# A change to a kernel

A Trainium2 kernel in raw Bass. Each change is traced through the code before it is run; then its result is given, and at the end why.

## The inputs

From the reference program:

~~~python
D_MODEL = 2048
BATCH = 1
SEQ = 256
DEPTH = 2
PLE_DIM = 256
D_FF = 4 * D_MODEL
NORM_EPS = 1e-6
ROPE_THETA = 500000.0
ROPE_FRACTION = 4
QBLK = 128
A_WIDTH = D_MODEL // 2
A_DV = 128
A_HEADS = A_WIDTH // A_DV
A_DC = A_DV // 2
A_IN = 3 * A_WIDTH
DIFF_SUBLN_EPS = 1e-5
B_WIDTH = D_MODEL // 2
B_HEAD = 64
B_HEADS = B_WIDTH // B_HEAD
DECAY_LORA = max(32, int(round(1.8 * D_MODEL ** 0.5 / 32)) * 32)
AAA_LORA = max(32, int(round(1.8 * D_MODEL ** 0.5 / 32)) * 32)
GATE_LORA = max(32, int(round(0.6 * D_MODEL ** 0.8 / 32)) * 32)
B_IN = 3 * B_WIDTH + DECAY_LORA + AAA_LORA + GATE_LORA
LNX_EPS = 64e-5
AB_IN = A_IN + B_IN
C_HEADS = 16
C_HEAD_DIM = D_MODEL // C_HEADS
C_KV_HEADS = 4
C_REP = C_HEADS // C_KV_HEADS
C_WIDTH = C_HEADS * C_HEAD_DIM
IDX_HEADS = 16
IDX_DIM = 64
TOPK_MAX = 256
LN_EPS = 1e-6
C_IN = C_WIDTH + 2 * C_KV_HEADS * C_HEAD_DIM + IDX_HEADS * IDX_DIM + IDX_DIM + IDX_HEADS
kernel_name = 'hybrid_diffattn_rwkv7_dsa_block'
~~~

The reference program's inputs, by name, type and shape:

~~~text
x: float32 [1, 256, 2048]
p: float32 [2, 1, 256, 256]
positions: int32 [1, 256]
mix_pre_g: float32 [2, 2048]
mix_post_g: float32 [2, 2048]
mlp_pre_g: float32 [2, 2048]
mlp_post_g: float32 [2, 2048]
w_mlp_up: float32 [2, 2048, 8192]
w_mlp_down: float32 [2, 8192, 2048]
w_ple_proj: float32 [2, 256, 2048]
w_ple_gate: float32 [2, 2048, 2048]
ple_post_g: float32 [2, 2048]
ab_w_in: float32 [1, 2048, 6592]
ab_w_out: float32 [1, 2048, 2048]
diff_lq1: float32 [1, 64]
diff_lk1: float32 [1, 64]
diff_lq2: float32 [1, 64]
diff_lk2: float32 [1, 64]
diff_subln_g: float32 [1, 128]
rwkv_mu: float32 [1, 3520]
rwkv_w0: float32 [1, 1024]
rwkv_w2: float32 [1, 96, 1024]
rwkv_a0: float32 [1, 1024]
rwkv_a2: float32 [1, 96, 1024]
rwkv_g2: float32 [1, 256, 1024]
rwkv_k_k: float32 [1, 1024]
rwkv_k_a: float32 [1, 1024]
rwkv_r_k: float32 [1, 16, 64]
rwkv_lnx_g: float32 [1, 1024]
rwkv_lnx_b: float32 [1, 1024]
c_w_in: float32 [1, 2048, 4176]
c_w_out: float32 [1, 2048, 2048]
idx_k_g: float32 [1, 64]
idx_k_b: float32 [1, 64]
~~~

## The kernel

This version passes the check below. Parts that the changes do not touch are left out, as marked.

~~~python
from contextlib import ExitStack, contextmanager
import math
import numpy as np
import concourse.bass as bass
from concourse import mybir
F32 = mybir.dt.float32
F32R = mybir.dt.float32r
BF16 = mybir.dt.bfloat16
I32 = mybir.dt.int32
ALU = mybir.AluOpType
ACT = mybir.ActivationFunctionType
AX = mybir.AxisListType
P = 128
T = 256
TT = T // P
D = 2048
# ... lines 17 to 36 left out
W = 512
# ... lines 38 to 42 left out
    for st in plan:
# ... lines 44 to 51 left out
        self.eng, self.sem, self.n, self.extra = eng, sem, 0, 0
# ... lines 53 to 63 left out
def build(nc, A, plan=FULL):
# ... lines 65 to 67 left out
    def sem(name):
        if name not in sems:
            sems[name] = ctx.enter_context(nc.semaphore(name))
        return sems[name]
# ... lines 72 to 100 left out
    st2 = at("st2", [P, 8], F32, 119.6875)
    rstd_m = at("rstd_m", [P, TT], F32, 119.71875)
    rstd_h = at("rstd_h", [P, TT], F32, 119.75)
    lam = at("lam", [P, 4], F32, 119.78125)
    first_half = at("first_half", [P, 6], F32, 119.8125)
    m = at("m", [P, TT, D], F32, 120)
    gpost = at("gpost", [P, D], F32, 136)
    hid = at("hid", [P, 2, TT, W], F32, 144)
    hTh = at("hTh", [P, KT, T], F32R, 152)
    hTl = at("hTl", [P, KT, T], F32R, 168)
    wple = at("wple", [P, 2, D], F32, 184)
    pT = at("pT", [P, 2, T], F32, 200)
    pin = at("pin", [P, TT, PLE], F32, 202)
    gate = at("gate", [P, TT, W], F32, 144)
    za = at("za", [P, TT, A_IN], F32, 120)
    zb = at("zb", [P, TT, B_IN], F32, 144)
    zprev = at("zprev", [P, 2, TT, W], F32, 171.5)
    mu = at("mu", [P, 2, W], F32, 179.5)
    qkT = at("qkT", [P, 2, T], F32, 183.5)
    sm = at("sm", [P, 2, 3 * P], F32, 185.5)
    pe_ = at("pe_", [P, 2, 3 * P], F32, 188.5)
    at_ = at("at_", [P, 3 * P], F32, 191.5)
    atT = at("atT", [P, 3, P], F32, 193)
    cau3 = at("cau3", [P, 3 * P], F32, 194.5)
    rt = at("rt", [P, 4, 64], F32, 196)
    lqk = at("lqk", [P, 4, A_DC], F32, 197)
    mx = at("mx", [P, 4, 4], F32, 198)
    subg = at("subg", [P, A_DV], F32, 118.5)
    r16 = at("r16", [P, 16], F32, 118.4375)
    asq = at("asq", [P, TT, AW], F32, 64)
    posi = at("posi", [P, TT], I32, 144)
    posf = at("posf", [P, TT], F32, 144.125)
    freq = at("freq", [P, 24], F32, 144.25)
    angle = at("angle", [P, 96], F32, 144.5)
    lw = at("lw", [P, TT, BW], F32, 183.5)
    av = at("av", [P, TT, BW], F32, 191.5)
    gv = [at(f"gv{tt}", [P, BW], F32, (179.5, 199.5)[tt]) for tt in range(TT)]
    kkv = at("kkv", [P, TT, BW], F32, 171.5)
    kk0 = za[:, :, AW:3 * AW].rearrange("p t (f c) -> p t f c", f=2)[:, :, :, 0:W]
    p_kk = at("p_kk", [P, BW], F32, 199.5)
    kk_sq = at("kk_sq", [P, BW], F32, 199.5)
    w2 = at("w2", [P, BW], F32, 48)
    a2 = at("a2", [P, BW], F32, 52)
    g2 = at("g2", [P, 2, BW], F32, 56)
    p_ka = at("p_ka", [P, BW], F32, 72)
    p_rk = at("p_rk", [P, BW], F32, 76)
    lnx_g = at("lnx_g", [P, BW], F32, 48)
    lnx_b = at("lnx_b", [P, BW], F32, 52)
    rkr = at("rkr", [P, TT, BW], F32, 56)
    loraT = at("loraT", [P, 4, T], F32, 203.5)
    ex1 = at("ex1", [P, TT, BW], F32, 80)
    ex2 = at("ex2", [P, TT, BW], F32, 88)
    bon = at("bon", [P, TT, B_HEADS], F32, 118)
    nrm = at("nrm", [P, TT, B_HEADS], F32, 118.125)
    WL = at("WL", [P, 8, 4], F32, 118.25)
    XT = [[at(f"{n}T{tt}", [P, 8, P], F32, (80 + 4 * i, (124, 128, 136, 140)[i])[tt])
           for i, n in enumerate(("A", "B", "K", "R"))] for tt in range(TT)]
    tmp_set = [[at(f"{n}{s}", [P, 4, P], F32, 96 + 2 * i + 8 * s) for i, n in
                enumerate(("MT", "Ti", "Y1"))] for s in range(2)]
    NT = at("NT", [P, 16, P], F32, 16)
    PT = at("PT", [P, 16, P], F32, 24)
    QT = at("QT", [P, 16, P], F32, 32)
    TTi = at("TTi", [P, 16, P], F32, 40)
    Xs = at("Xs", [P, BW], F32, 183.5)
    Us = at("Us", [P, BW], F32, 187.5)
    ST = at("ST", [P, 8, P], F32, 203.5)
    GAIN = {"ab_in": 0, "c_in": 1, "mlp0": 2, "mlp1": 3}
    def w_chunks(w, Q):
        v = w.rearrange("(Q q k p) n -> Q q p k n", q=4, k=4, p=P)
        return [v[Q, q] for q in range(4)]
    order = []
    for st_ in plan:
        order += {"ab": ["ab_in", "ab_out"], "c": ["c_in", "c_out"]}.get(st_, [st_])
    width = lambda st: C_W if st == "c_in" else W
    nxt = {a: (order[i + 1] if i + 1 < len(order) else None) for i, a in enumerate(order)}
    prv = {a: (order[i - 1] if i else None) for i, a in enumerate(order)}
    read_out = {"ab_in": ("ev_ab_in", 1, 12), "ab_out": ("m_out", 1, 3), "c_in": ("ev_c_in", 1, 8),
                "c_out": ("m_out", 1, 3), "mlp0": ("ev_dn", 1, 15), "mlp1": ("ev_dn", 1, 15),
                "ple0": ("ev_ple", 1, 3), "ple1": ("ev_ple", 1, 3)}
    updates = lambda st: st != order[0] and not st.endswith("_out")
# ... lines 181 to 187 stand in the diff
    for kind in ("xT", "xT_hi", "xT_lo"):
        counts[kind] = lambda st: 8
    for kind in ("sq_done", "hT", "hT_hi", "hT_lo", "ev_up", "ev_dn"):
        counts[kind] = lambda st: 16 if st.startswith("mlp") else 0
    for kind, n_ in (("gated", 4), ("emb", 4), ("ev_ple", 4), ("ple_in", 32), ("pT_mm", 1), ("pT", 1)):
        counts[kind] = lambda st, n_=n_: n_ if st.startswith("ple") else 0
    def mark(kind, st, v):
        before = order[:order.index(st)] if st in order else order
        return sem(kind), sum(counts[kind](a) for a in before) + v
    landed = [sem(f"landed{q}") for q in range(4)]
    hi_ready, lo_ready = sem("hi_ready"), sem("lo_ready")
    mm_used = sem("mm_used")
    def load_slab(sp, s, w, col, n, first=False):
        for q in range(4):
            if not first:
                sp.wait_ge(lo_ready, 4 * s - 3 + q)
            sp.dma_start(raw[:, q, :, 0:n], w[q][:, :, bass.ds(col, n)]).then_inc(landed[q], 16)
    def split_hi(act, s, q, n=W, fresh=False):
        act.wait_ge(landed[q], 16 * (s + 1))
        if not fresh:
            act.wait_ge(mm_used, 4 * s + q - 1)
        act.activation(whi[:, q % 2, :, 0:n], raw[:, q, :, 0:n], ACT.Copy).then_inc(hi_ready, 1)
    def split_lo(dve, s, q, n=W):
        dve.wait_ge(hi_ready, 4 * s + q + 1)
        dve.tensor_tensor(wlo[:, q % 2, :, 0:n], raw[:, q, :, 0:n], whi[:, q % 2, :, 0:n].bitcast(F32),
                          ALU.subtract).then_inc(lo_ready, 1)
    def mm_slab(pe, s, par_, n=W, free=None, before=None, lhs=(uTh, uTl)):
        if free:
            pe.wait_ge(*free)
        for q in range(4):
            if before:
                before(q)
            pe.wait_ge(lo_ready, 4 * s + q + 1)
            for k in range(4):
                for tt in range(TT):
                    o = bank[2 * par_ + tt][:, 0:n]
                    xh = lhs[0][:, 4 * q + k, tt * P:(tt + 1) * P]
                    xl = lhs[1][:, 4 * q + k, tt * P:(tt + 1) * P]
                    hi, lo = whi[:, q % 2, k, 0:n], wlo[:, q % 2, k, 0:n]
                    pe.matmul(o, xh, hi, start=(q == 0 and k == 0), stop=False)
                    pe.matmul(o, xh, lo, start=False, stop=False)
                    last = pe.matmul(o, xl, hi, start=False, stop=(q == 3 and k == 3))
            last.then_inc(mm_used, 1)
    def T_pe(pe, st, src, ready, b):
        for pr in range(2):
            g = 2 * b + pr
            if g >= 4:
                pe.wait_ge(*mark("xT_lo", st, g - 3))
            if g == 3 and st == order[0]:
                pe.wait_ge(sem("gpre_ready"), 1)
            if g == 3 and st.startswith("ple"):
                pe.wait_ge(*mark("pT", st, 1))
            for kk in range(2):
                for tt in range(TT):
                    if pr == 0 and kk == 0:
                        pe.wait_ge(*ready(tt, b))
                    c = (2 * pr + kk) * P
                    last = pe.transpose(bank[4 + g % 4][:, (2 * kk + tt) * P:(2 * kk + tt + 1) * P],
                                        src(tt, b)[:, c:c + P], ident[:])
            last.then_inc(sem("xT"), 1)
    def T_act(act, st, b, gain=None):
        for pr in range(2):
            g = 2 * b + pr
            act.wait_ge(*mark("xT", st, g + 1))
            for kk in range(2):
                k = 2 * g + kk
                sc = 1.0 if gain is None else gpre[:, gain, k:k + 1]
                last = act.activation(uTh[:, k, :], bank[4 + g % 4][:, kk * T:(kk + 1) * T], ACT.Copy, scale=sc)
            last.then_inc(sem("xT_hi"), 1)
    def T_dve(dve, st, b, gain=None):
        for pr in range(2):
            g = 2 * b + pr
            dve.wait_ge(*mark("xT_hi", st, g + 1))
            for kk in range(2):
                k = 2 * g + kk
                x = bank[4 + g % 4][:, kk * T:(kk + 1) * T]
                if gain is None:
                    last = dve.tensor_tensor(uTl[:, k, :], x, uTh[:, k, :].bitcast(F32), ALU.subtract)
                else:
                    last = dve.scalar_tensor_tensor(out=uTl[:, k, :], in0=x, scalar=gpre[:, gain, k:k + 1],
                                                    in1=uTh[:, k, :].bitcast(F32), op0=ALU.mult,
                                                    op1=ALU.subtract)
            last.then_inc(sem("xT_lo"), 1)
    def pe_first(pe, st, s, par_, src, ready, n=W, free=None):
        T_pe(pe, st, src, ready, 0)
        def before(q):
            for b in {0: (1,), 1: (), 2: (2, 3), 3: ()}[q] if st == "ab_out" else (q + 1,) if q < 3 else ():
                T_pe(pe, st, src, ready, b)
            pe.wait_ge(*mark("xT_lo", st, 2 * q + 2))
        mm_slab(pe, s, par_, n, free, before)
    def act_first(act, st, s, n, gain, squares=None):
        for b in range(4):
            if squares and st != order[0]:
                squares(b)
            T_act(act, st, b, gain)
            if b == 0 and st == order[0]:
                split_hi(act, s, 1, n, True)
            if squares and st == order[0]:
                squares(b)
            if b >= 2:
                split_hi(act, s, b, n)
    last_junk = [None]
    def square(act, x, total, signal, i, prev=None):
        prev = prev or last_junk[0]
        if prev:
            act.wait_ge(*prev)
        last_junk[0] = (signal, i)
        return act.activation(junk[:], x, ACT.Square, accum_out=total).then_inc(signal, 1)
    def h_src(tt, b):
        return h[:, tt, b * W:(b + 1) * W]
    def h_squares(act, st):
        def squares(b):
            for tt in range(TT):
# ... lines 301 to 309 stand in the diff
        link(dve.tensor_scalar(y.bitcast(I32), x.bitcast(I32), 1, None, ALU.logical_shift_right))
        link(dve.tensor_scalar(y.bitcast(I32), y.bitcast(I32), -1.0, float(0x5F3759DF), ALU.mult, ALU.add))
        for i in range(3):
            link(dve.tensor_tensor(t, y, y, ALU.mult))
            link(dve.scalar_tensor_tensor(out=t, in0=t, scalar=-0.5, in1=x, op0=ALU.mult, op1=ALU.mult))
            last = dve.scalar_tensor_tensor(out=y if i < 2 else x, in0=t, scalar=1.5, in1=y, op0=ALU.add,
                                            op1=ALU.mult)
            if i < 2:
                link(last)
        return last
    def rstd_from(dve, link, src, out_, n, eps):
        link(dve.tensor_reduce(out_, src, AX.X, ALU.add))
        link(dve.tensor_scalar(out_, out_, 1.0 / n, eps, ALU.mult, ALU.add))
        return rsqrt(dve, link, out_)
    def h_update(dve, link, st, prev, b):
        if b == 0:
# ... lines 326 to 356 stand in the diff
            h_update(dve, link, st, prev, 0)
            h_update(dve, link, st, prev, 1)
        T_dve(dve, st, 0, gain)
        split_lo(dve, s, 1, n)
        T_dve(dve, st, 1, gain)
        for b in (2, 3):
            T_dve(dve, st, b, gain)
            split_lo(dve, s, b, n)
        if gain is not None:
            dve.wait_ge(*mark("h_sq", st, 8))
            rstd_from(dve, link, hss[:], rstd_h[:], D, NORM_EPS).then_inc(sem("rstd"), 1)
    def prologue(fn, eng, st):
        if st == order[0]:
            fn(eng, base[st], 0, width(st), *((True,) if fn is split_hi else ()))
        elif prv[st].endswith("_in"):
            for q in range(2):
                fn(eng, base[st], q, width(st))
    def free_of(st, i):
        if i >= 2:
            return mark(read_out[st][0], st, read_out[st][1] * (i - 1))
        if prv[st] is None:
            return None
        name, by, v = read_out[prv[st]]
        return mark(name, prv[st], by * (v + i))
    N_CONSTS = 7
    HALF_A, HALF_C = A_DC // 8, C_HD // 8
    chain = sem("pool_chain")
    def pool_setup(pool):
        n = [0]
        def link(ins):
            ins.then_inc(chain, 1)
            n[0] += 1
            pool.wait_ge(chain, n[0])
        def keep(ap, pattern, cm, base_, op=ALU.is_ge, fill=0.0):
            return pool.affine_select(out=ap, in_=ap, compare_op=op, fill=fill, base=base_, pattern=pattern,
                                      channel_multiplier=cm)
        link(pool.memset(ident[:], 0.0))
        keep(ident[:], [[-1, P]], 1, 0, ALU.not_equal, 1.0).then_inc(sem("consts"), 1)
        link(pool.memset(m_su[:], 1.0))
        v = m_su[:].rearrange("p (j c) -> p j c", c=CH)
        link(keep(v, [[-CH, 2], [0, CH]], 1, 0))
        keep(v, [[CH, 2], [1, CH]], -1, -1).then_inc(sem("consts"), 1)
        link(pool.memset(m_ui[:], 1.0))
        v = m_ui[:].rearrange("p (j c) -> p j c", c=CH)
        link(keep(v, [[-CH, 2], [0, CH]], 1, 0))
        keep(v, [[CH, 2], [1, CH]], -1, 0).then_inc(sem("consts"), 1)
        link(pool.memset(m_l1[:], 0.0))
        v = m_l1[:].rearrange("p (j c) -> p j c", c=2)[:, :, 1:2]
        keep(v, [[-2, P // 2], [0, 1]], 1, 0, ALU.not_equal, 1.0).then_inc(sem("consts"), 1)
        link(pool.memset(m_lvt[:], 0.0))
        for i in range(6):
            b = 1 << i
            v = m_lvt[:, i, :].rearrange("p (j c) -> p j c", c=2 * b)[:, :, 0:b]
            link(pool.memset(v, 1.0))
            link(keep(v, [[-2 * b, P // (2 * b)], [0, b]], 1, -b))
            link(keep(v, [[2 * b, P // (2 * b)], [0, b]], -1, 2 * b - 1))
        pool.memset(st2[:, 6:7], 0.0).then_inc(sem("consts"), 1)
        link(pool.memset(causal[:], 0.0))
        keep(causal[:, P:T], [[-1, P]], 1, 0, ALU.is_ge, NEG).then_inc(sem("consts"), 1)
        pool.memset(st2[:, 7:8], 0.0).then_inc(sem("consts"), 1)
        for half, f0 in ((HALF_A, 0), (HALF_C, HALF_A)):
            for j in range(half):
                v = np.float32(THETA) ** (-(np.float32(j) * np.float32(2.0) / np.float32(2 * half)))
                pool.memset(freq[:, f0 + j:f0 + j + 1], float(np.float32(v))).then_inc(sem("freqs"), 1)
        with nc.allow_non_contiguous_dma(reason="256 positions"):
            pool.dma_start(posi[:], A["positions"][0].rearrange("(t p) -> p t", p=P)).then_inc(sem("pos_in"), 16)
    def act_setup(act):
        act.wait_ge(sem("gpre_T"), 1)
        act.activation(gpre[:], bank[7][:, 0:4 * KT], ACT.Copy).then_inc(sem("gpre_ready"), 1)
        act.wait_ge(sem("gpre_ready"), 1)
    def dve_setup(dve, link):
        dve.wait_ge(sem("gpre_ready"), 1)
    def step(fn, eng, s, st, nn, done, n=None, mid=None, skip=False, last=False):
        n = n or width(st)
        if not skip:
            fn(eng, s, 2, n)
            fn(eng, s, 3, n)
        if mid:
            mid()
        if nn:
# ... lines 437 to 443 left out
    def next_width(st):
        return width(nxt[st]) if nxt[st] and not st.endswith("_in") else None
# ... lines 446 to 465 left out
    def mlp_pe(pe, l, Q):
        st = f"mlp{l}"
# ... lines 468 to 472 left out
        if first:
            pe_first(pe, st, s, par_(0), h_src, h_ready(st), W, free_of(st, 0))
# ... lines 475 to 490 left out
    def mlp_act(act, l, Q):
        st = f"mlp{l}"
        first = isinstance(Q, int) and Q == 0
        final = isinstance(Q, int) and Q == 3
        for r in range(8):
# ... lines 496 to 506 left out
            def squares():
                act.wait_ge(*mark("ev_dn", f"mlp{l}", 4 * Q + j + 1))
                for tt in range(TT):
                    square(act, m[:, tt, j * W:(j + 1) * W], ssq[:, tt, j:j + 1], *mark("m_sq", st, 2 * j + tt + 1))
# ... lines 511 to 515 left out
        st = f"mlp{l}"
# ... lines 517 to 534 left out
    def ple_pe(pe, l):
        st = f"ple{l}"
# ... lines 537 to 544 left out
        for j in range(4):
            s = base[st] + j
            if j == 0:
                pe_first(pe, st, s, s % 2, h_src, h_ready(st), W, free_of(st, 0))
# ... lines 549 to 556 left out
    def ple_act(act, l):
        st = f"ple{l}"
# ... lines 559 to 561 left out
        for j in range(4):
            s = base[st] + j
            def sigmoid():
# ... lines 565 to 569 left out
                for tt in range(TT):
                    square(act, m[:, tt, j * W:(j + 1) * W], ssq[:, tt, j:j + 1], *mark("m_sq", st, 2 * j + tt + 1))
            step(split_hi, act, s, st, W if j < 3 else next_width(st), sigmoid, skip=(j == 0), last=(j == 3))
    def ple_dve(dve, link, l):
        st = f"ple{l}"
# ... lines 575 to 585 left out
    def out_act(act, st):
# ... lines 587 to 589 left out
        for j in range(4):
            s = base[st] + j
            def keep():
# ... lines 593 to 595 left out
                for tt in range(TT):
                    square(act, bank[2 * (s % 2) + tt][:], ssq[:, tt, j:j + 1], *mark("m_sq", st, 2 * j + tt + 1))
                for tt in range(TT):
                    last = act.activation(m[:, tt, j * W:(j + 1) * W], bank[2 * (s % 2) + tt][:], ACT.Copy)
                last.then_inc(sem("m_out"), 1)
# ... lines 601 to 621 left out
    def tr_pe(pe, name, groups, banks, first_waits=()):
        for w in first_waits:
            pe.wait_ge(*w)
        for g, items in enumerate(groups):
            if g >= len(banks):
                o = g - len(banks)
                pe.wait_ge(sem(f"{name}_out{o % 2}"), o // 2 + 1)
            for i, x in enumerate(items):
# ... lines 630 to 632 left out
    def tr_out(eng, name, outs, banks, me):
        for g, (o, rows, c0, c1) in enumerate(outs):
            if g % 2 == me:
# ... lines 636 to 638 left out
                ins.then_inc(sem(f"{name}_out{me}"), 1)
    def tr_all(eng, name, n):
        for me in range(2):
            if (n + 1 - me) // 2:
                eng.wait_ge(sem(f"{name}_out{me}"), (n + 1 - me) // 2)
# ... lines 644 to 652 left out
        for tt in range(TT):
# ... lines 654 to 665 left out
        link(dve.scalar_tensor_tensor(out=kq, in0=ang, scalar=-1.0, in1=ang, op0=ALU.mult, op1=ALU.max))
# ... lines 667 to 686 left out
    def ab_in_pe(pe):
        st, b = "ab_in", base["ab_in"]
        ev = sem("ev_ab_in")
        for i, (_, _, n) in enumerate(ab_slabs):
            if i == 0:
                pe_first(pe, st, b, b % 2, h_src, h_ready(st), W, free_of(st, 0))
# ... lines 693 to 708 left out
    def ab_in_act(act):
        st, b = "ab_in", base["ab_in"]
        prologue(split_hi, act, st)
        act_first(act, st, b, W, GAIN[st], h_squares(act, st))
        for i, (dst, col, n) in enumerate(ab_slabs):
# ... lines 714 to 750 left out
    def ab_in_pool(pool):
        for i, n in enumerate(("diff_lq1", "diff_lk1", "diff_lq2", "diff_lk2")):
# ... lines 753 to 758 left out
        for i, (_, col, n) in enumerate(ab_slabs[R0:]):
# ... lines 760 to 786 left out
        for tt in range(TT):
# ... lines 788 to 802 left out
        for tt in range(TT):
# ... lines 804 to 839 left out
    def ab_in_dve(dve, link):
        st, b = "ab_in", base["ab_in"]
        prologue(split_lo, dve, st)
        h_first(dve, link, st, b, W, GAIN[st], prv[st])
        for i, (_, _, n) in enumerate(ab_slabs):
# ... lines 845 to 907 left out
        for tt, cols, _ in PARTS3:
# ... lines 909 to 922 left out
        for tt, cols, _ in PARTS3:
# ... lines 924 to 930 left out
        for tt, cols, _ in PARTS3:
# ... lines 932 to 942 left out
        for tt, cols, _ in PARTS3:
# ... lines 944 to 964 left out
        for tt, _, n in PARTS3:
# ... lines 966 to 986 left out
        for tt in range(TT):
# ... lines 988 to 1016 left out
        for tt in range(TT):
# ... lines 1018 to 1022 left out
        for tt in range(TT):
# ... lines 1024 to 1061 left out
        for tt in range(TT):
# ... lines 1063 to 1114 left out
        for tt in range(TT):
# ... lines 1116 to 1123 left out
        for tt in range(TT):
# ... lines 1125 to 1240 left out
        for tt in range(TT):
# ... lines 1242 to 1245 left out
        for tt in range(TT):
# ... lines 1247 to 1261 left out
        link(dve.scalar_tensor_tensor(out=t1[:], in0=av[:], scalar=-1.0, in1=over_t(p_ka), op0=ALU.add, op1=ALU.mult))
        link(dve.scalar_tensor_tensor(out=kv, in0=t1[:], scalar=1.0, in1=kv, op0=ALU.add, op1=ALU.mult))
# ... lines 1264 to 1270 left out
        for tt in range(TT):
# ... lines 1272 to 1279 left out
        for tt in range(TT):
# ... lines 1281 to 1377 left out
    mb = at("mb", [P, TT, T], F32, 184)
# ... lines 1379 to 1397 left out
    def c_side_pe(pe, t):
        if t == T_QI:
            pe.wait_ge(sem("qi_roped"), 1)
            for g in range(4):
                for j, hp in enumerate((2 * g, 2 * g + 1)):
# ... lines 1403 to 1424 left out
        for n, (i, _, t_tr, b) in enumerate(qk_blocks):
# ... lines 1426 to 1439 left out
    def c_side_act(act, t):
# ... lines 1441 to 1457 left out
        for n, (i, _, t_tr, b) in enumerate(qk_blocks):
# ... lines 1459 to 1463 left out
    def c_side_dve(dve, link, t):
# ... lines 1465 to 1493 left out
        for n, (i, t_rope, _, _) in enumerate(qk_blocks):
# ... lines 1495 to 1520 left out
        if t - T_TOPK in range(4 * TT):
# ... lines 1522 to 1529 left out
            if part == 3:
                link(dve.tensor_scalar(mb[:, tt, 0:nk], sc, TAKEN / 2, NEG, ALU.is_gt, ALU.mult))
                link(dve.tensor_tensor(mb[:, tt, 0:nk], mb[:, tt, 0:nk], ca, ALU.add))
    def c_in_pe(pe):
        st, b = "c_in", base["c_in"]
        pe_first(pe, st, b, b % 2, h_src, h_ready(st), c_slabs[0][1], free_of(st, 0))
# ... lines 1536 to 1554 left out
        st, b = "c_in", base["c_in"]
# ... lines 1556 to 1568 left out
        st, b = "c_in", base["c_in"]
# ... lines 1570 to 1573 left out
    def c_pool(pool):
        pool.wait_ge(sem("ev_c_in"), 1)
        for i, n in enumerate(("idx_k_g", "idx_k_b")):
# ... lines 1577 to 1637 left out
    def c_dve(dve, link):
        c_side_dve(dve, link, 4 * N_C + 1)
        prologue(split_lo, dve, "c_out")
        for i in range(nu + 1):
            if i < nu:
                tt, hp = c_units[i]
                nk = (tt + 1) * P
                dve.wait_ge(sem("c_scores"), i + 1)
                if i >= 2:
                    dve.wait_ge(sem("c_exp"), 2 * (i - 1))
                x = psum[:, 1024 * (i % 2):1024 * (i % 2) + 1024].rearrange("p (c k) -> p c k", c=2)[:, :, 0:nk]
                y = smc[:, i % 2, :, 0:nk]
                dve.scalar_tensor_tensor(out=y, in0=x, scalar=C_HD ** -0.5,
                                         in1=mb[:, tt, 0:nk].unsqueeze(1).broadcast_to([P, 2, nk]), op0=ALU.mult,
                                         op1=ALU.add).then_inc(sem("c_masked"), 1)
                dve.wait_ge(sem("c_masked"), i + 1)
                link(dve.tensor_reduce(mxc[:, i % 2, 0:2], y, AX.X, ALU.max))
                dve.tensor_scalar(mxc[:, i % 2, 2:4], mxc[:, i % 2, 0:2], -1.0, None,
                                  ALU.mult).then_inc(sem("c_max"), 1)
            if i >= 1:
                u = i - 1
                tt, hp = c_units[u]
                dve.wait_ge(sem("c_exp"), 2 * u + 2)
                if u >= 4:
                    dve.wait_ge(sem("c_y"), u - 3)
                dve.reciprocal(rlc[:, u % 4, :], mxc[:, u % 2, 4:6]).then_inc(sem("c_rl"), 1)
                dve.wait_ge(sem("c_tr"), u + 1)
                if u >= 2:
                    dve.wait_ge(sem("c_pv"), u - 1)
                nq = 2 * (tt + 1)
                dve.tensor_copy(pcT[:, u % 2, 0:nq, :], bank[4 + u % 2][:, 0:nq * P]).then_inc(sem("c_wT"), 1)
    def y_src(st):
        y = za if st == "ab_out" else zc
        return lambda tt, b: (zb[:, tt, (b - 2) * W:(b - 1) * W] if st == "ab_out" and b >= 2 else
                              y[:, tt, b * W:(b + 1) * W])
    def y_ready(st):
        if st == "ab_out":
            return lambda tt, b: (sem("ya_done"), tt + 1) if b < 2 else (sem("yb_done"), tt + 1)
        return lambda tt, b: (sem("c_y"), nu)
    mats = {"ab_in": A["ab_w_in"][0], "ab_out": A["ab_w_out"][0], "c_in": A["c_w_in"][0], "c_out": A["c_w_out"][0]}
    end = order[-1]
    block = ctx.enter_context(nc.Block())
    @block.sync
    def _(sp):
        for i, g in enumerate((A["mix_pre_g"][0], A["mix_pre_g"][1], A["mlp_pre_g"][0], A["mlp_pre_g"][1])):
            sp.dma_start(g_rows[KT * i:KT * (i + 1), :], g.rearrange("(k p) -> k p", p=P)).then_inc(sem("gpre_in"), 16)
        for st in order:
            b = base[st]
            if st.startswith("mlp"):
                l = int(st[-1])
                up = A["w_mlp_up"][l]
                down = A["w_mlp_down"][l]
                def quarter(Q, first):
                    for j in range(4):
                        load_slab(sp, b + 8 * Q + j, w_chunks(up, 0), Q * 4 * W + j * W, W, first and j == 0)
                    for j in range(4):
                        load_slab(sp, b + 8 * Q + 4 + j, w_chunks(down, Q), j * W, W)
                quarter(0, b == 0)
                with sp.Fori(1, 4) as Q:
                    quarter(Q, False)
            elif st.startswith("ple"):
                for j in range(4):
                    load_slab(sp, b + j, w_chunks(A["w_ple_gate"][int(st[-1])], 0), j * W, W, b + j == 0)
            elif st == "ab_in":
                for i, c in enumerate(ab_cols):
                    if i == 0:
                        for q in range(4):
                            c4 = slice(q * W, (q + 1) * W)
                            sp.dma_start(h[:, :, c4], A["x"][0].rearrange("(t p) d -> p t d", p=P)[:, :, c4])\
                                .then_inc(sem(f"x_in{q}"), 16)
                            sp.dma_start(raw[:, q, :, :], w_chunks(mats[st], 0)[q][:, :, c:c + W])\
                                .then_inc(landed[q], 16)
                        continue
                    load_slab(sp, b + i, w_chunks(mats[st], 0), c, ab_slabs[i][2], b + i == 0)
            elif st == "c_in":
                w = w_chunks(mats[st], 0)
                for i, (col, n) in enumerate(c_slabs):
                    load_slab(sp, b + i, w, col, n, b + i == 0)
            else:
                if st == "ab_out":
# ... lines 1718 to 1724 stand in the diff
                .then_inc(sem("stored"), 16)
        sp.wait_ge(sem("stored"), 64)
    @block.gpsimd
    def _(pool):
        pool_setup(pool)
        for st in order:
            if st == "ab_in":
                ab_in_pool(pool)
                rwkv_pool(pool)
            if st.startswith("ple"):
                l = int(st[-1])
                if prv[st]:
                    pool.wait_ge(*mark("xT_lo", prv[st], 8))
                pool.dma_start(wple[:], A["w_ple_proj"][l].rearrange("(k p) n -> p k n", p=P))\
                    .then_inc(sem("ple_in"), 16)
                pool.dma_start(pin[:], A["p"][l, 0].rearrange("(t p) n -> p t n", p=P))\
                    .then_inc(sem("ple_in"), 16)
            if updates(st) and prv[st]:
                h_update_pool(pool, st, prv[st])
            if st == "c_in":
                c_pool(pool)
            if not st.endswith("_in"):
                g = {"ab_out": A["mix_post_g"][0], "c_out": A["mix_post_g"][1], "mlp0": A["mlp_post_g"][0],
                     "mlp1": A["mlp_post_g"][1], "ple0": A["ple_post_g"][0], "ple1": A["ple_post_g"][1]}[st]
                pool.wait_ge(*mark("xT_lo", st, 8))
                pool.dma_start(gpost[:], g.partition_broadcast(P)).then_inc(sem("gpost"), 16)
        h_update_pool(pool, "end", end)
    @block.scalar
    def _(act):
        act_setup(act)
        for st in order:
            if st.startswith("mlp"):
                l = int(st[-1])
                prologue(split_hi, act, st)
                act_first(act, st, base[st], W, GAIN[st], h_squares(act, st))
                mlp_act(act, l, 0)
                with act.Fori(1, 3) as Q:
                    mlp_act(act, l, Q)
                mlp_act(act, l, 3)
            elif st.startswith("ple"):
                prologue(split_hi, act, st)
                ple_act(act, int(st[-1]))
            elif st == "ab_in":
                ab_in_act(act)
                rwkv_act(act)
            elif st == "c_in":
                c_in_act(act)
                c_act(act)
            else:
                out_act(act, st)
    @block.vector
    def _(dve):
        link = Link(dve, sem("dve_chain"))
        dve_setup(dve, link)
        for st in order:
            if st.startswith("mlp"):
                l = int(st[-1])
                prologue(split_lo, dve, st)
                h_first(dve, link, st, base[st], W, GAIN[st], prv[st])
                mlp_dve(dve, l, 0)
                with dve.Fori(1, 3) as Q:
                    mlp_dve(dve, l, Q)
                mlp_dve(dve, l, 3)
            elif st.startswith("ple"):
                prologue(split_lo, dve, st)
                ple_dve(dve, link, int(st[-1]))
            elif st == "ab_in":
                ab_in_dve(dve, link)
                rwkv_dve(dve, link)
            elif st == "c_in":
                c_in_dve(dve, link)
                c_dve(dve, link)
            else:
                out_dve(dve, link, st)
        for b in range(2):
            h_update(dve, link, "end", end, b)
    @block.tensor
    def _(pe):
        pe.wait_ge(sem("consts"), 1)
        pe.wait_ge(sem("gpre_in"), 64)
        pe.transpose(bank[7][:, 0:4 * KT], g_rows[:], ident[0:4 * KT, 0:4 * KT]).then_inc(sem("gpre_T"), 1)
        for st in order:
            if st.startswith("mlp"):
                l = int(st[-1])
                mlp_pe(pe, l, 0)
                with pe.Fori(1, 4) as Q:
                    mlp_pe(pe, l, Q)
            elif st.startswith("ple"):
                ple_pe(pe, int(st[-1]))
            elif st == "ab_in":
                ab_in_pe(pe)
                rwkv_pe(pe)
            elif st == "c_in":
                c_in_pe(pe)
                c_pe(pe)
            else:
                out_pe(pe, st, y_src(st), y_ready(st))
    ctx.close()
def kernel(**inputs):
    from concourse import bacc
    from concourse.bass_utils import run_bass_kernel_spmd
    nc = bacc.Bacc("TRN2", target_bir_lowering=False, num_devices=1)
    arrays, A = {}, {}
    for name, a in inputs.items():
        a = np.ascontiguousarray(a)
        arrays[f"in_{name}"] = a
        A[name] = nc.dram_tensor(f"in_{name}", a.shape, mybir.dt.from_np(a.dtype), kind="ExternalInput").ap()
    A["out"] = nc.dram_tensor("out_0", (1, T, D), F32, kind="ExternalOutput").ap()
    build(nc, A)
    r = run_bass_kernel_spmd(nc, [arrays], core_ids=[0])
    return r.results[0]["out_0"]
~~~

## The check

Each version is built for the chip and then run in the instruction-level simulator with its race detector on. The run must end, and the outputs must be finite and agree with the reference within bounds. A version can fail by a data race, a semaphore race, a deadlock, NaN or inf, wrong values, a read of memory that it has not written, or a refusal by the build. The simulator fills memory that was never written with NaN and refuses most reads of bytes that still belong to an earlier tile.

## Change 1, to the kernel above

~~~diff
--- before.py
+++ after.py
@@ -181,7 +181,7 @@
     counts = {"m_sq": lambda st: 0 if st.endswith("_in") else 8,
               "m_out": lambda st: 4 if st.endswith("_out") else 0,
               "h_ready": lambda st: 4 if updates(st) else 0, "h_late": lambda st: 4 if updates(st) else 0,
-              "m_late": lambda st: 8 if updates(st) else 0, "rstd_m": lambda st: 1 if updates(st) else 0,
+              "m_gained": lambda st: 8 if updates(st) else 0, "m_late": lambda st: 4 if updates(st) else 0, "rstd_m": lambda st: 1 if updates(st) else 0,
               "gpost": lambda st: 0 if st.endswith("_in") else 16,
               "ev_ab_in": lambda st: 0, "ev_c_in": lambda st: 0,
               "h_sq": lambda st: 8 if st in GAIN else 0, "rstd": lambda st: 1 if st in GAIN else 0}
@@ -301,9 +301,12 @@
                 act.wait_ge(*h_ready(st)(tt, b))
                 square(act, h_src(tt, b), hss[:, tt, b:b + 1], *mark("h_sq", st, 2 * b + tt + 1))
         return squares
+    def late(st):
+        return 3 if st == "end" else 2
     def h_ready(st):
         return lambda tt, b: ((sem(f"x_in{b}"), 16) if st == order[0] else
-                              mark("h_ready" if b < 2 else "h_late", st, 2 * (b % 2) + tt + 1))
+                              mark("h_ready", st, 2 * b + tt + 1) if b < late(st) else
+                              mark("h_late", st, 2 * (b - late(st)) + tt + 1))
     def rsqrt(dve, link, x):
         n = x.free_size()
         y, t = nwt[:, 0, 0:n], nwt[:, 1, 0:n]
@@ -326,31 +329,27 @@
             dve.wait_ge(*mark("m_sq", prev, 8))
             rstd_from(dve, link, ssq[:], rstd_m[:], D, NORM_EPS).then_inc(sem("rstd_m"), 1)
             dve.wait_ge(*mark("rstd_m", st, 1))
-            dve.wait_ge(*mark("gpost", prev, 16))
+        dve.wait_ge(*mark("m_gained", st, 2 * b + 2))
+        for tt in range(TT):
+            dve.scalar_tensor_tensor(out=h_src(tt, b), in0=m[:, tt, b * W:(b + 1) * W], scalar=rstd_m[:, tt:tt + 1],
+                                     in1=h_src(tt, b), op0=ALU.mult, op1=ALU.add).then_inc(sem("h_ready"), 1)
+    def h_update_pool(pool, st, prev):
+        pool.wait_ge(*mark("gpost", prev, 16))
+        for b in range(4):
+            pool.wait_ge(*mark("m_sq", prev, 2 * b + 2))
             if prev.endswith("_out"):
-                dve.wait_ge(*mark("m_out", prev, 2))
-        for tt in range(TT):
-            mb = m[:, tt, b * W:(b + 1) * W]
-            link(dve.scalar_tensor_tensor(out=mb, in0=mb, scalar=rstd_m[:, tt:tt + 1],
-                                          in1=gpost[:, b * W:(b + 1) * W], op0=ALU.mult, op1=ALU.mult))
-            dve.tensor_tensor(h_src(tt, b), h_src(tt, b), mb, ALU.add).then_inc(sem("h_ready"), 1)
-    def h_update_pool(pool, st, prev):
-        pool.wait_ge(*mark("m_sq", prev, 8))
-        pool.wait_ge(*mark("gpost", prev, 16))
-        if prev.endswith("_out"):
-            pool.wait_ge(*mark("m_out", prev, 4))
-        for b in (2, 3):
+                pool.wait_ge(*mark("m_out", prev, b + 1))
             for tt in range(TT):
                 mb = m[:, tt, b * W:(b + 1) * W]
-                pool.tensor_tensor(mb, mb, gpost[:, b * W:(b + 1) * W], ALU.mult).then_inc(sem("m_late"), 1)
-            if b == 2:
-                pool.wait_ge(*mark("rstd_m", st, 1))
+                pool.tensor_tensor(mb, mb, gpost[:, b * W:(b + 1) * W], ALU.mult).then_inc(sem("m_gained"), 1)
+        pool.wait_ge(*mark("rstd_m", st, 1))
+        for b in range(late(st), 4):
             for tt in range(TT):
-                mb = m[:, tt, b * W:(b + 1) * W]
-                pool.wait_ge(*mark("m_late", st, 4 * (b - 2) + 1 + tt))
+                mb, i = m[:, tt, b * W:(b + 1) * W], 2 * (b - late(st)) + tt + 1
+                pool.wait_ge(*mark("m_gained", st, 2 * b + tt + 1))
                 pool.tensor_tensor(mb, mb, rstd_m[:, tt:tt + 1].broadcast_to([P, W]),
                                    ALU.mult).then_inc(sem("m_late"), 1)
-                pool.wait_ge(*mark("m_late", st, 4 * (b - 2) + 3 + tt))
+                pool.wait_ge(*mark("m_late", st, i))
                 pool.tensor_tensor(h_src(tt, b), h_src(tt, b), mb, ALU.add).then_inc(sem("h_late"), 1)
     def h_first(dve, link, st, s, n, gain, prev):
         if prev:
@@ -1718,7 +1717,7 @@
                     sp.wait_ge(sem("gated_y"), 8)
                 for j in range(4):
                     load_slab(sp, b + j, w_chunks(mats[st], 0), j * W, W)
-        for i, b in enumerate((0, 2, 1, 3)):
+        for b in range(4):
             sp.wait_ge(*h_ready("end")(1, b))
             c4 = slice(b * W, (b + 1) * W)
             sp.dma_start(A["out"][0].rearrange("(t p) d -> p t d", p=P)[:, :, c4], h[:, :, c4])\
~~~

### Trace

**Step 1. The hunks in order.**
- Hunk 1: `counts` gains `"m_gained"` (8 per updating stage), and `"m_late"` falls from 8 to 4.
- Hunk 2: new `late(st)`, 3 for `"end"` and 2 otherwise; `h_ready` now divides columns between `h_ready` and `h_late` by it.
- Hunk 3: `h_update` (vector) loses its `gpost` and `m_out` waits and its gain multiply, waits on `m_gained`, and does one fused `m * rstd_m + h`. `h_update_pool` multiplies all four column blocks of `m` by `gpost`, then scales and adds blocks `late(st)` to 3.
- Hunk 4: the output stores go in order `for b in range(4)` instead of `(0, 2, 1, 3)`.

**Step 2. Counts of the new semaphores in an ordinary stage.** `mark(kind, st, v)` sums `counts[kind]` over earlier stages and adds v.
- The pool does `for b in range(4)`, two tiles each, `.then_inc(sem("m_gained"), 1)`: 8, equal to the constant.
- With `late(st)` = 2 the second loop is b = 2, 3: i = 1, 2, 3, 4, so 4 `m_late` and 4 `h_late` increments. Both match.
- The vector side, called from `h_first` with b = 0 and 1, gives `h_ready` 4.

Names and offsets agree for every stage inside `order`.

**Step 3. The removed vector waits.** The block lost `gpost` 16 and `m_out` 2. Is `gpost` still read on vector? No: the fused instruction reads `m`, `rstd_m` and `h` only. The `m_out` ordering now comes through the pool: `pool.wait_ge(*mark("m_out", prev, b + 1))` stands before the gain of block b, and vector waits for `m_gained` 2b+2, that is 2 for b = 0 and 4 for b = 1. The two tiles of block b are the increments 2b+1 and 2b+2 of one in-order engine, so vector sees gained data.

**Step 4. Does the early gain overwrite `m` while it is being squared?** The pool now starts block b at `m_sq` 2b+2 rather than 8. In `mlp_act` and `ple_act` the squares for block j carry `mark("m_sq", st, 2 * j + tt + 1)`, so 2b+2 means both tiles of that block have been read. They read only `m[:, tt, j * W:(j + 1) * W]`. In `out_act` the squares read PSUM and the copy to `m` increments `m_out` once per j, after both tiles. The bodies of some vector producers are left out, but the printed squares already wait for the producer (`ev_dn`, 4Q+j+1 in the MLP). No printed access to that slice is left unordered.

**Step 5. Pool instructions among themselves.** The Trainium skill states that consecutive Pool instructions do not synchronise the Q7 cores with each other; the chained ones here are checked for a wait at each link. Scale of `mb` waits for `m_gained` 2b+tt+1: for b = 2, tt = 0 that is 5, exactly its gain. The add waits for `m_late` i, the scale's own increment. Each link is covered by a wait.

**Step 6. Cyclic waiting in an ordinary stage?** The first pool loop needs only `gpost` and scalar's `m_sq`/`m_out`. Vector makes `rstd_m` after `m_sq` 8 with no pool wait before it; then it waits for `m_gained`; the pool waits for `rstd_m` only after all gains are issued. No cycle appears here.

**Step 7. Operands of the fused instruction.** `scalar_tensor_tensor` takes `m` and `h` from SBUF, both starting at partition 0, and a `[P, 1]` scalar. `rstd_m` is waited for by `dve.wait_ge(*mark("rstd_m", st, 1))` at b = 0, ahead of b = 1 on the same queue. In-place output on `h` covers the same elements as `in1`. Legal, and dropping `link` is harmless, since no later vector instruction in the function reads that result; the first reader waits on `h_ready`.

**Step 8. The `"end"` update, where `late` differs.** `"end"` is not in `order`, so `before = order` and all stages are summed; call the `h_ready` sum H.
- The pool: `for b in range(late(st), 4)` is b = 3 alone: `h_late` gets 2.
- The vector block, printed after the last hunk and in no hunk, is `for b in range(2):` / `h_update(dve, link, "end", end, b)`: b = 0 and b = 1, each incrementing `h_ready` twice.

So the final `h_ready` value is H + 4. Which engine adds block 2? Pool gains it but starts adding at 3; vector stops at 1. Neither does.

**Step 9. The reader of block 2.** The sync queue runs `sp.wait_ge(*h_ready("end")(1, b))`.
- b = 0: 0 < 3, `h_ready` H + 2. Met.
- b = 1: H + 4. Met.
- b = 2: 2 < 3, so `mark("h_ready", "end", 2 * 2 + 1 + 1)` is H + 6. The semaphore stops at H + 4.
- b = 3 would be `h_late` + 2, which the pool does reach, but it stands behind b = 2 on the queue.

Could another increment of `h_ready` supply the missing 2? The only printed increment is in `h_update`, and every `_in`, MLP and PLE call is before `"end"` and counted in H at 4 per updating stage, as the waits of later stages require. The sync queue therefore stays at the third store, and `sp.wait_ge(sem("stored"), 64)` is never reached; only 32 can be counted.

**Step 10. Does something milder come before it?** A missing add on block 2 would be a wrong value, but nothing stores that block because the wait stands in front. The store order of hunk 4 by itself merely follows the new producer split. No earlier race or unready read was found in steps 3 to 7.

**Step 11. Forecast.** The stage-internal rearrangement appears ordered. The end split does not agree between the vector loop (two blocks) and `late("end")` = 3 (three blocks expected). That is certain on every schedule: sync waits for `h_ready` H + 6 with H + 4 as its last value. The run is expected to stop in a hang at the third output store.

Verdict before the run: it deadlocks (chance of passing: 3 in 100).

### Result

The version deadlocked.

~~~text
DeadlockException: Deadlock detected!
simulate(): machine quiescent with 5 timeline(s) still parked — deadlock:
  The program has branches, so an instruction said to be still to come may never run.
  Core 0: SP is stuck at I-1183 (DMACopy, kernel.py:1723): h_ready (Sem114) is 24 and must be >= 26. Everything found on this core that adds to it has run; DVE I-7046 (TensorScalarPtr, kernel.py:334) is the last in program order.
  Core 0: PE is stuck at I-16761 (EventSemaphore, just after kernel.py:553): barrier_Pool_Activation_PE_DVE_SP_release (Sem97) is 0 and must be >= 1. PL I-16768 (EventSemaphore) would add 4, but comes 1 instruction after I-16767, where PL is stuck.
  Core 0: PL is stuck at I-16767 (EventSemaphore, just after kernel.py:353): barrier_Pool_Activation_PE_DVE_SP_gather (Sem96) is 3 and must be >= 4. SP I-16764 (Drain, just after kernel.py:1723) would add 1, but comes 3 instructions after I-1183, where SP is stuck.
  Core 0: ACT is stuck at I-16759 (EventSemaphore, just after kernel.py:295): barrier_Pool_Activation_PE_DVE_SP_release (Sem97) is 0 and must be >= 1. PL I-16768 (EventSemaphore) would add 4, but comes 1 instruction after I-16767, where PL is stuck.
  Core 0: DVE is stuck at I-16763 (EventSemaphore, just after kernel.py:334): barrier_Pool_Activation_PE_DVE_SP_release (Sem97) is 0 and must be >= 1. PL I-16768 (EventSemaphore) would add 4, but comes 1 instruction after I-16767, where PL is stuck.
~~~

## Trying a fix

Steps 8 and 9 found it: SP needs `h_ready` 26 (H + 6) with H = 20, and the last increment leaves 24. The vector loop must supply block 2; `range(late("end"))` takes its bound from the pool's and readers' split, keeping the intended division.

~~~diff
--- before.py
+++ after.py
@@ -1796,5 +1796,5 @@
             else:
                 out_dve(dve, link, st)
-        for b in range(2):
+        for b in range(late("end")):
             h_update(dve, link, "end", end, b)
     @block.tensor
~~~

Vector now handles blocks 0, 1 and 2, so `h_ready` reaches 26 and the third store can go. The new call waits for `m_gained` 6 past its base, which the pool issues before waiting for `rstd_m`, so no cycle arises. Block 3 stays with the pool, and the four stores give `stored` 64. What remains is the risk that the earlier gain multiply races with a left-out access to `m`. Chance of passing: 90 in 100.

The patched version passed the check.

The run confirms that the third call supplies the two missing `h_ready` increments and that the stores complete with outputs in bounds; the patched version was not run on a chip. The patch cures the fault: block 2 of `h` really gets its update. The only wait that it adds is the one for `m_gained` inside the third `h_update` call, which that block's update needs, and it gives up no part of the change. The early gains passed only together with the rest, so no run proves them alone, and left-out accesses to `m` remain unread.

## Why change 1 failed

The rule that decides the case is that a wait for a count needs that many increments to exist; it comes from the code and the message. Before the change, `h_ready` split the columns at `b < 2` for `"end"` too, which matched both the closing `range(2)` and the pool's `for b in (2, 3):`. The Trainium skill's page on debugging hangs lists an unsatisfiable semaphore wait as a cause of a hang, so a chip would hang too (not run).

The trace in hindsight. The forecast of a deadlock at the third output store was right, and steps 8 and 9 decided it. The message does not show `stored`, so the 32 that step 9 gives as the most it can count rests on the code.

Step 4 rested partly on left-out producer bodies, and step 2 on left-out vector bodies for the `h_ready` count of the `c_in` and PLE stages. The result agrees with five updating stages of 4 before `"end"`. The patched version changes only the final loop, so the check found no fault in the early gains of steps 3 to 5; that settles nothing about the chip.

To carry over. When a change moves the split of work between two engines through a helper such as `late(st)`, check each loop bound on both sides, callers outside the diff included, and count the increments against the largest wait for each special case.
